# A change to a kernel

A Trainium2 kernel in Tile. Each change is traced through the code before it is run; then its result is given, and at the end why.

## The inputs

From the reference program:

~~~python
D_MODEL = 2048
BATCH = 1
SEQ = 256
DEPTH = 1
CHUNK = 64
HEAD_DIM = 128
MIX_WIDTH = D_MODEL
N_HEADS_FOX = MIX_WIDTH // (2 * HEAD_DIM)
N_HEADS_SB = MIX_WIDTH // (2 * HEAD_DIM)
WIDTH_FOX = N_HEADS_FOX * HEAD_DIM
WIDTH_SB = N_HEADS_SB * HEAD_DIM
IN_COLS = 3 * WIDTH_FOX + N_HEADS_FOX + 3 * WIDTH_SB
D_FF = ((8 * D_MODEL // 3 + 255) // 256) * 256
CONV_WIDTH = 3
Q_BLOCK = 128
EPS = 1e-6
kernel_name = "fox_stickbreak_hybrid_convffn"
_drawn_inputs = setup_inputs
def setup_inputs(seed: int = 0) -> dict:
    key = jax.random.key(seed)
    ks = jax.random.split(key, 14)
    nrm = jax.random.normal
    f32 = jnp.float32
    return {
        "x": nrm(ks[0], (BATCH, SEQ, D_MODEL), f32),
        "attn_norm": 1.0 + 0.02 * nrm(ks[1], (DEPTH, D_MODEL), f32),
        "w_in": nrm(ks[2], (DEPTH, D_MODEL, IN_COLS), f32) * D_MODEL ** -0.5,
        "b_forget": 3.0 + 0.5 * nrm(ks[3], (DEPTH, N_HEADS_FOX), f32),
        "q_norm": 1.0 + 0.02 * nrm(ks[4], (DEPTH, HEAD_DIM), f32),
        "k_norm": 1.0 + 0.02 * nrm(ks[5], (DEPTH, HEAD_DIM), f32),
        "out_norm_fox": 1.0 + 0.02 * nrm(ks[6], (DEPTH, WIDTH_FOX), f32),
        "out_norm_sb": 1.0 + 0.02 * nrm(ks[7], (DEPTH, WIDTH_SB), f32),
        "w_out": nrm(ks[8], (DEPTH, MIX_WIDTH, D_MODEL), f32) * MIX_WIDTH ** -0.5,
        "ffn_norm": 1.0 + 0.02 * nrm(ks[9], (DEPTH, D_MODEL), f32),
        "w_up": nrm(ks[10], (DEPTH, D_MODEL, 2 * D_FF), f32) * D_MODEL ** -0.5,
        "conv_w": nrm(ks[11], (DEPTH, CONV_WIDTH, 2 * D_FF), f32) * CONV_WIDTH ** -0.5,
        "conv_b": 0.02 * nrm(ks[12], (DEPTH, 2 * D_FF), f32),
        "w_down": nrm(ks[13], (DEPTH, D_FF, D_MODEL), f32) * D_FF ** -0.5,
    }
def setup_inputs(seed=0):
    import zlib
    import numpy as np
    out = dict(_drawn_inputs(seed))
    spreads = {}
    factors = {'q_norm': 6.291,
     'k_norm': 5.396,
     'out_norm_fox': 5.074,
     'out_norm_sb': 5.313,
     'ffn_norm': 4.844,
     'conv_b': 5.169}
    for name, (base, spread) in spreads.items():
        noise = np.random.default_rng([zlib.crc32(name.encode()), seed]).standard_normal(out[name].shape)
        drawn = base * np.exp(spread * noise) if base else spread * noise
        out[name] = __import__('jax').numpy.asarray(drawn.astype(out[name].dtype))
    for name, factor in factors.items():
        out[name] = (out[name] * factor).astype(out[name].dtype)
    return out
~~~

## The kernel

This version passes the check below.

~~~python
from collections import deque
from contextlib import ExitStack, nullcontext
import concourse.bass as bass
import concourse.tile as tile
from concourse import mybir
from concourse._compat import with_exitstack
F32 = mybir.dt.float32
F32R = mybir.dt.float32r
AF = mybir.ActivationFunctionType
ALU = mybir.AluOpType
AX = mybir.AxisListType
P = 128
D = 2048
S = 256
NT = S // P
KT = D // P
HD = 128
NH = 8
WF = NH * HD
IN_COLS = 6 * WF + NH
DFF = 5632
NFT = DFF // P
EPS = 1e-6
BIG = -1.0e30
QSCALE = HD ** -0.5
C_ID, C_TRI, C_ONE = (P * i for i in range(3))
C_ROW = 3 * P
R_A, R_B, R_C, R_01, R_2, R_3, R_H = 0, 1, 2, 3, 4, 5, 6
C_MF = C_ROW + R_H + NH
C_MS, C_NTRI, C_NONE = (C_MF + P * i for i in range(1, 4))
C_COLS = C_MF + 4 * P
AHEAD = 200
WINDOW = 2
FFN_PARTS = [(max(f, 0), f + 8) for f in range(-4, NFT - 4, 8)]
@with_exitstack
def hybrid_layer(
    ctx: ExitStack,
    tc: tile.TileContext,
    x: bass.AP,
    attn_norm: bass.AP,
    w_in: bass.AP,
    b_forget: bass.AP,
    q_norm: bass.AP,
    k_norm: bass.AP,
    out_norm_fox: bass.AP,
    out_norm_sb: bass.AP,
    w_out: bass.AP,
    ffn_norm: bass.AP,
    w_up: bass.AP,
    conv_w: bass.AP,
    conv_b: bass.AP,
    w_down: bass.AP,
    cst: bass.AP,
    out: bass.AP,
):
    nc = tc.nc
    act, dve = nc.scalar, nc.vector
    act.preload_act_table_set("natural_log_exp_and_others")
    xf = x.rearrange("b s d -> (b s) d")
    of = out.rearrange("b s d -> (b s) d")
    wi, wo, wu, wd = w_in[0], w_out[0], w_up[0], w_down[0]
    const = ctx.enter_context(tc.tile_pool(name="const", bufs=1))
    big = ctx.enter_context(tc.tile_pool(name="big", bufs=1))
    small = ctx.enter_context(tc.tile_pool(name="small", bufs=4))
    psa = ctx.enter_context(tc.tile_pool(name="psa", bufs=2, space=bass.MemoryType.PSUM))
    psb = ctx.enter_context(tc.tile_pool(name="psb", bufs=2, space=bass.MemoryType.PSUM))
    def f32(t):
        return t.bitcast(F32)
    NC2 = 2 * NFT
    cs = const.tile([P, C_MF], F32, name="cs")
    prow = const.tile([50, P], F32, name="prow")
    bf = const.tile([P, NH], F32, name="bf")
    x2 = big.tile([P, NT, D], F32, name="x2")
    xt = [x2[:, t, :] for t in range(NT)]
    xp = xf.rearrange("(t p) d -> p t d", p=P)
    def load_x(k, n):
        nc.sync.dma_start(x2[:, :, k * P : (k + n) * P], xp[:, :, k * P : (k + n) * P])
    with tc.high_priority(offset=AHEAD):
        load_x(0, 2)
        nc.sync.dma_start(cs[:, :P], cst[:, :P])
        nc.sync.dma_start(prow[:KT, :], attn_norm[0].rearrange("(n p) -> n p", p=P))
    ident = cs[:, C_ID : C_ID + P]
    tri = cs[:, C_TRI : C_TRI + P]
    tri_one = cs[:, C_TRI : C_TRI + 2 * P]
    ones = cs[:, C_ONE : C_ONE + P]
    def row(i):
        return cs[:, C_ROW + i : C_ROW + i + 1]
    def load_parameters(masks):
        r0 = KT
        for src, n in (
            (ffn_norm, KT), (out_norm_fox, NH), (out_norm_sb, NH), (q_norm, 1), (k_norm, 1)
        ):
            nc.sync.dma_start(prow[r0 : r0 + n, :], src[0].rearrange("(n p) -> n p", p=P))
            r0 += n
        nc.sync.dma_start(cs[:, P:], cst[:, P:C_MF])
        nc.sync.dma_start(masks, cst[:, C_MF:])
        nc.sync.dma_start(bf, b_forget.to_broadcast([P, NH]))
    def rsqrt(out_, ss, scale, n):
        a = small.tile([P, n], F32, name="rs_a", tag=f"rs_a{n}")
        y = small.tile([P, n], F32, name="rs_y", tag=f"rs_y{n}")
        u = small.tile([P, n], F32, name="rs_u", tag=f"rs_u{n}")
        dve.tensor_scalar(a, ss, scale, EPS, op0=ALU.mult, op1=ALU.add)
        act.activation(y, a, AF.Ln)
        act.activation(y, y, AF.Exp, scale=-0.5)
        dve.tensor_tensor(u, a, y, op=ALU.mult)
        dve.tensor_tensor(u, u, y, op=ALU.mult)
        dve.tensor_scalar(u, u, -0.5, 1.5, op0=ALU.mult, op1=ALU.add)
        dve.tensor_tensor(out_, y, u, op=ALU.mult)
    pcol = const.tile([P, 50], F32, name="pcol")
    ga = const.tile([P, KT], F32, name="ga")
    g_ffn = pcol[:, KT : 2 * KT]
    g_fox, g_sb = pcol[:, 2 * KT : 2 * KT + NH], pcol[:, 2 * KT + NH : 2 * KT + 2 * NH]
    g_q, g_k = pcol[:, 48:49], pcol[:, 49:50]
    def columns(dst, rows, n):
        pp = psb.tile([P, 512], F32, name="pp", tag="t")
        nc.tensor.transpose(pp[:, :n], rows, ident[:n, :n])
        dve.tensor_copy(dst, pp[:, :n])
    hT = big.tile([P, KT, 2, S], F32R, name="hT")
    def transposed_split(k, g):
        ps = psb.tile([P, 2, S], F32, name="ps_x", tag="t")
        for j in range(2):
            for t in range(NT):
                nc.tensor.transpose(
                    ps[:, j, t * P : (t + 1) * P], xt[t][:, (k + j) * P : (k + j + 1) * P], ident
                )
        for j in range(2):
            i = k + j
            act.activation(hT[:, i, 0, :], ps[:, j, :], AF.Identity, scale=g[:, i : i + 1])
            dve.scalar_tensor_tensor(
                hT[:, i, 1, :], ps[:, j, :], g[:, i : i + 1], f32(hT[:, i, 0, :]),
                op0=ALU.mult, op1=ALU.subtract,
            )
    def sums_of_squares(ss, c):
        for t in range(NT):
            junk = late.tile([P, 512], F32, name="junk", tag="raw", bufs=4)
            act.activation(junk, xt[t][:, c * 512 : (c + 1) * 512], AF.Square, accum_out=ss[:, t, c : c + 1])
    def token_factors(ss, n):
        rstd = const.tile([P, NT], F32, name=f"rstd{n}")
        ssum = small.tile([P, NT], F32, name="ssum", tag="ssum")
        dve.tensor_reduce(ssum, ss, axis=AX.X, op=ALU.add)
        rsqrt(rstd, ssum, 1.0 / D, NT)
        dg = []
        for t in range(NT):
            dg.append(small.tile([P, P], F32, name="dg", tag="dg", bufs=2))
            dve.tensor_scalar(dg[t], ident, rstd[:, t : t + 1], None, op0=ALU.mult)
        return rstd, dg
    def in_every_partition(dg, n, pool):
        R = pool.tile([P, S], F32, name=f"R{n}")
        pr = psb.tile([P, S], F32, name="pr", tag="t")
        for t in range(NT):
            nc.tensor.matmul(pr[:, t * P : (t + 1) * P], ones, dg[t], start=t == 0, stop=t == NT - 1)
        dve.tensor_copy(R, pr)
        return R
    waiting = deque()
    def step():
        for g in list(waiting)[:WINDOW]:
            if next(g, g) is g:
                waiting.remove(g)
    def finish():
        while waiting:
            step()
    def load(src, into=None):
        raw = into if into is not None else wraw.tile([P, 2048], F32, name="w_raw", tag="w_raw")
        a, b = src.shape[1:]
        nc.sync.dma_start(raw[:, : a * b].rearrange("p (a b) -> p a b", a=a), src)
        return raw
    def split(raw, a, b):
        hi = whi.tile([P, 2048], F32R, name="w_hi", tag="w_hi")
        lo = wlo.tile([P, 2048], F32R, name="w_lo", tag="w_lo")
        n = a * b
        act.copy(hi[:, :n], raw[:, :n])
        dve.tensor_tensor(lo[:, :n], raw[:, :n], f32(hi[:, :n]), op=ALU.subtract)
        return (
            hi[:, :n].rearrange("p (a b) -> p a b", a=a),
            lo[:, :n].rearrange("p (a b) -> p a b", a=a),
        )
    def weights(src, a, b):
        with tc.high_priority(offset=AHEAD):
            return split(load(src), a, b)
    def rows_of(w, k0, n, c0, cols):
        return w[k0 * P : (k0 + n) * P, c0 : c0 + cols].rearrange("(k p) c -> p k c", p=P)
    def in_three(accs, parts, n, lhs, starts, stops):
        hi, lo = parts
        order = [(i, l, hi) for i in range(n) for l in range(2)] + [(i, 0, lo) for i in range(n)]
        for j, (i, l, r) in enumerate(order):
            for t, o in enumerate(accs):
                nc.tensor.matmul(
                    o, lhs(i, l, t), r[:, i, :], start=starts and j == 0,
                    stop=stops and j == 3 * n - 1, skip_group_check=len(accs) == 1 and not starts,
                )
    def of_half(h, part, t):
        return h[:, part, t * P : (t + 1) * P]
    def token_major(lhs, w, k0, nk, c0, cols, pieces=None, before=None):
        acc = psa.tile([P, NT, 512], F32, name="acc", tag="acc")
        k = 0
        for n in pieces or [4] * (nk // 4):
            if before:
                before(k, n)
            parts = weights(rows_of(w, k0 + k, n, c0, cols), n, cols)
            in_three(
                [acc[:, t, :cols] for t in range(NT)], parts, n,
                lambda i, part, t: of_half(lhs(k + i), part, t), k == 0, k + n == nk,
            )
            k += n
            step()
        return acc
    def from_features(acc, parts, kh, n=8):
        hi, lo = parts
        for i0 in range(0, 8, n):
            for i in range(i0, i0 + n):
                k = 8 * kh + i
                for j in range(2):
                    nc.tensor.matmul(
                        acc[:, j, :], hi[:, i, j * P : (j + 1) * P],
                        hT[:, k].rearrange("p a b -> p (a b)"), start=k == 0, stop=False,
                    )
            for i in range(i0, i0 + n):
                k = 8 * kh + i
                for j in range(2):
                    nc.tensor.matmul(
                        acc[:, j, S:], lo[:, i, j * P : (j + 1) * P], hT[:, k, 0, :],
                        start=False, stop=k == KT - 1,
                    )
    def feature_major(w, c0, pool, tag):
        acc = pool.tile([P, 2, 512], F32, name="pu", tag=tag)
        for kh in range(2):
            from_features(acc, weights(rows_of(w, 8 * kh, 8, c0, 2 * P), 8, 2 * P), kh)
            step()
        return acc
    def summed(pool, acc, tag, **kw):
        t2 = pool.tile([P, 2, S], F32, name="t2", tag=tag, **kw)
        with tc.high_priority(offset=2 * AHEAD):
            act.copy(t2, acc[:, :, S:])
            dve.tensor_tensor(t2, acc[:, :, :S], t2, op=ALU.add)
        return t2
    with ExitStack() as actx:
        at = actx.enter_context(tc.tile_pool(name="at", bufs=1))
        pss = actx.enter_context(tc.tile_pool(name="pss", bufs=2, space=bass.MemoryType.PSUM))
        tmp = actx.enter_context(tc.tile_pool(name="tmp", bufs=2))
        wraw = actx.enter_context(tc.tile_pool(name="wraw", bufs=3))
        whi = actx.enter_context(tc.tile_pool(name="whi", bufs=2))
        wlo = actx.enter_context(tc.tile_pool(name="wlo", bufs=2))
        late = actx.enter_context(tc.tile_pool(name="late", bufs=1))
        def project(c0, cols, **kw):
            return token_major(lambda k: hT[:, k], wi, 0, KT, c0, cols, **kw)
        def scaled(dst, ps, t):
            act.activation(dst, ps, AF.Identity, scale=rstd1[:, t : t + 1])
        def to_heads(dst, rows, t, scale):
            ps = psb.tile([P, 4, P], F32, name="ps_h", tag="t")
            for h in range(4):
                nc.tensor.transpose(ps[:, h, :], rows[:, h * HD : (h + 1) * HD], ident)
            act.activation(dst[:, :, t * P : (t + 1) * P], ps, AF.Identity, scale=scale)
        def fox_rows(acc, dst, g):
            rows = []
            for t in range(NT):
                raw = late.tile([P, 512], F32, name="raw", tag="raw", bufs=4)
                scaled(raw, acc[:, t, :], t)
                rows.append(raw)
            for t in range(NT):
                raw = rows[t]
                r3 = raw.rearrange("p (h d) -> p h d", h=4)
                sq = late.tile([P, 512], F32, name="sq", tag="raw", bufs=4)
                dve.tensor_tensor(sq, raw, raw, op=ALU.mult)
                ss = small.tile([P, 4], F32, name="ss", tag="ss")
                dve.tensor_reduce(ss, sq.rearrange("p (h d) -> p h d", h=4), axis=AX.X, op=ALU.add)
                r = small.tile([P, 4], F32, name="r", tag="r")
                rsqrt(r, ss, 1.0 / HD, 4)
                dve.tensor_tensor(r3, r3, r.unsqueeze(2).to_broadcast([P, 4, HD]), op=ALU.mult)
            yield
            yield
            for t in range(NT):
                to_heads(dst, rows[t], t, g)
                yield
        oT = [late.tile([P, 2, S], F32R, name=f"oT{h}") for h in range(2 * NH - 4)]
        oT += [hT[:, KT - 4 + i] for i in range(4)]
        ssq = [late.tile([P, S], F32, name=f"ssq{i}") for i in range(2)]
        def attended(po, h, g, group):
            o = oT[group * NH + h]
            act.activation(o[:, 0, :], po, AF.Identity, scale=g[:, h : h + 1])
            dve.scalar_tensor_tensor(
                o[:, 1, :], po, g[:, h : h + 1], f32(o[:, 0, :]), op0=ALU.mult, op1=ALU.subtract
            )
            if h == 0:
                act.activation(ssq[group], po, AF.Square)
            else:
                sq = tmp.tile([P, S], F32, name="osq", tag="t1", bufs=3)
                act.activation(sq, po, AF.Square)
                dve.tensor_tensor(ssq[group], ssq[group], sq, op=ALU.add)
        def opening(k, n):
            if k % 4 and k > 2:
                return
            n = 2 if k < 4 else 4
            with tc.high_priority(offset=AHEAD):
                if k == 0:
                    columns(ga, prow[:KT, :], KT)
                else:
                    load_x(k, n)
                for j in range(k, k + n, 2):
                    transposed_split(j, ga)
        acc_q0 = project(0, 512, pieces=(2,) * 8, before=opening)
        masks = late.tile([P, 4 * P], F32, name="masks", tag="raw", bufs=4)
        load_parameters(masks)
        ss1 = const.tile([P, NT, 4], F32, name="ss1")
        for c in range(4):
            sums_of_squares(ss1, c)
        rstd1, dg1 = token_factors(ss1, 1)
        columns(pcol, prow, 50)
        identR = at.tile([P, P], F32R, name="identR")
        masksR = at.tile([P, 4 * P], F32R, name="masksR")
        dve.tensor_copy(identR, ident)
        dve.tensor_copy(masksR, masks)
        maskS, ntri = masksR[:, P : 2 * P], masksR[:, 2 * P :]
        mask2 = f32(masksR[:, :P]).unsqueeze(1).to_broadcast([P, 2, P])
        gq = const.tile([P, 1], F32, name="gq")
        dve.tensor_scalar(gq, g_q, QSCALE, None, op0=ALU.mult)
        def heads_tile(name):
            return at.tile([P, 4, S], F32, name=name, tag="qk", bufs=4)
        qT0 = heads_tile("qA0")
        waiting.append(fox_rows(acc_q0, qT0, gq))
        step()
        vA = at.tile([P, NT, WF], F32, name="vA")
        lf = at.tile([P, 2, NT, NH], F32, name="lf")[:, 0]
        for j in range(3):
            acc = project(2 * WF + 344 * j, 344)
            n = 344 if j < 2 else 336
            for t in range(NT):
                scaled(vA[:, t, 344 * j : 344 * j + n], acc[:, t, :n], t)
                if j == 2:
                    dve.scalar_tensor_tensor(
                        lf[:, t, :], acc[:, t, 336:344], rstd1[:, t : t + 1], bf,
                        op0=ALU.mult, op1=ALU.add,
                    )
        chi = at.tile([P, S], F32R, name="chi")
        cL = at.tile([P, S], F32R, name="cL")
        cR = at.tile([P, S], F32, name="cR")
        def gates():
            la = tmp.tile([P, NT, NH], F32, name="la", tag="la")
            act.activation(la, lf, AF.Abs)
            act.activation(la, la, AF.Exp, scale=-1.0)
            act.activation(la, la, AF.Ln, bias=1.0)
            dve.scalar_tensor_tensor(lf, lf, 0.0, la, op0=ALU.min, op1=ALU.subtract)
            lrep = tmp.tile([P, NT, 16, NH], F32, name="lrep", tag="t1", bufs=3)
            for t in range(NT):
                dve.tensor_copy(lrep[:, t], lf[:, t, :].unsqueeze(1).to_broadcast([P, 16, NH]))
            yield
            pc = psb.tile([P, 512], F32, name="pc", tag="t")
            l0 = lrep[:, 0].rearrange("p a b -> p (a b)")
            l1 = lrep[:, 1].rearrange("p a b -> p (a b)")
            nc.tensor.matmul(pc[:, :S], l0, tri_one, start=True, stop=False)
            nc.tensor.matmul(pc[:, P:S], l1, tri, start=False, stop=True)
            clo = tmp.tile([P, S], F32, name="clo", tag="t1", bufs=3)
            act.copy(chi, pc[:, :S])
            dve.tensor_tensor(clo, pc[:, :S], f32(chi), op=ALU.subtract)
            ct = tmp.tile([P, S], F32, name="ct", tag="t1", bufs=3)
            dve.tensor_scalar(ct, clo, row(R_B), row(R_C), op0=ALU.mult, op1=ALU.add)
            dve.scalar_tensor_tensor(cL, f32(chi), row(R_A), ct, op0=ALU.mult, op1=ALU.add)
            ct2 = tmp.tile([P, S], F32, name="ct2", tag="t1", bufs=3)
            dve.tensor_scalar(ct2, clo, row(R_3), row(R_01), op0=ALU.mult, op1=ALU.add)
            dve.scalar_tensor_tensor(cR, f32(chi), row(R_2), ct2, op0=ALU.mult, op1=ALU.add)
        waiting.append(gates())
        step()
        def fox_head(h, qT, kT, first):
            while any(g in waiting for g in first):
                yield
            cRh = tmp.tile([P, S], F32R, name="cRh", tag="cRh")
            dve.tensor_scalar(cRh, cR, row(R_H + h), None, op0=ALU.mult)
            yield
            ps = pss.tile([P, 3, P], F32, name="ps_s", tag="s")
            q, k = qT[:, h % 4, :], kT[:, h % 4, :]
            s0, s1 = ps[:, 0, :], ps[:, 1:3, :].rearrange("p a b -> p (a b)")
            nc.tensor.matmul(s0, q[:, :P], k[:, :P], start=True, stop=False)
            nc.tensor.matmul(s1, q[:, P:], k, start=False, stop=False)
            nc.tensor.matmul(s0, cL[:, :P], cRh[:, :P], start=False, stop=False)
            nc.tensor.matmul(s1, cL[:, P:], cRh, start=False, stop=True)
            diagonal = ps[:, 0::2, :]
            dve.tensor_tensor(diagonal, diagonal, mask2, op=ALU.add)
            nm = small.tile([P, NT], F32, name="nm", tag="nm")
            dve.tensor_reduce(nm[:, 0:1], s0, axis=AX.X, op=ALU.max, negate=True)
            dve.tensor_reduce(nm[:, 1:2], s1, axis=AX.X, op=ALU.max, negate=True)
            l = small.tile([P, NT], F32, name="l", tag="l")
            pr = tmp.tile([P, 3, P], F32, name="pr", tag="pr")
            p0, p1 = pr[:, 0, :], pr[:, 1:3, :].rearrange("p a b -> p (a b)")
            act.activation(p0, s0, AF.Exp, bias=nm[:, 0:1], accum_out=l[:, 0:1])
            act.activation(p1, s1, AF.Exp, bias=nm[:, 1:2], accum_out=l[:, 1:2])
            rl = small.tile([P, NT], F32, name="rl", tag="rl")
            dve.reciprocal(rl, l)
            dve.tensor_scalar(p0, p0, rl[:, 0:1], None, op0=ALU.mult)
            dve.tensor_scalar(p1, p1, rl[:, 1:2], None, op0=ALU.mult)
            yield
            yield
            pt = pss.tile([P, 3, P], F32, name="ps_p", tag="s")
            for i in range(3):
                nc.tensor.transpose(pt[:, i, :], pr[:, i, :], ident)
            pT = tmp.tile([P, 3, P], F32, name="pT", tag="pT")
            act.copy(pT, pt)
            yield
            po = psb.tile([P, S], F32, name="ps_o", tag="t")
            hs = slice(h * HD, (h + 1) * HD)
            nc.tensor.matmul(po, vA[:, 0, hs], pT[:, 0:2, :].rearrange("p a b -> p (a b)"), start=True, stop=False)
            nc.tensor.matmul(po[:, P:], vA[:, 1, hs], pT[:, 2, :], start=False, stop=True)
            attended(po, h, g_fox, 0)
        for half in range(2):
            if half:
                qT = heads_tile("qA1")
                waiting.append(fox_rows(project(512, 512), qT, gq))
                step()
            else:
                qT = qT0
            kT = heads_tile(f"kA{half}")
            waiting.append(fox_rows(project(WF + 512 * half, 512), kT, g_k))
            step()
            first = list(waiting)
            for h in range(4 * half, 4 * half + 4):
                waiting.append(fox_head(h, qT, kT, first))
        B0 = 3 * WF + NH
        R1 = in_every_partition(dg1, 1, at)
        R1q = at.tile([P, S], F32, name="R1q")
        dve.tensor_scalar(R1q, R1, QSCALE, None, op0=ALU.mult)
        def sb_heads(c0, scale, name):
            dst = heads_tile(name)
            for i in range(0, 4, 2):
                acc = feature_major(wi, c0 + i * P, psa, "acc")
                t2 = summed(tmp, acc, "t2", bufs=1)
                dve.tensor_tensor(
                    dst[:, i : i + 2, :], t2, scale.unsqueeze(1).to_broadcast([P, 2, S]), op=ALU.mult
                )
            return dst
        def sb_head(h, qT, kT, v):
            q, k = qT[:, h % 4, :], kT[:, h % 4, :]
            ps = pss.tile([P, 3, P], F32, name="ps_z", tag="s")
            z0, z1 = ps[:, 0:2, :].rearrange("p a b -> p (a b)"), ps[:, 2, :]
            zz = ps.rearrange("p a b -> p (a b)")
            mm = nc.tensor.matmul
            mm(z0, k[:, :P], q, start=True, stop=False)
            mm(z1, k[:, P:], q[:, P:], start=False, stop=False)
            mm(ps[:, 0, :], identR, maskS, start=False, stop=False)
            mm(z1, identR, maskS, start=False, stop=True)
            e = tmp.tile([P, 3 * P], F32, name="e", tag="pr")
            act.activation(e, zz, AF.Abs)
            act.activation(e, e, AF.Exp, scale=-1.0)
            act.activation(e, e, AF.Ln, bias=1.0)
            sp = tmp.tile([P, 3 * P], F32, name="sp", tag="sp", bufs=1)
            dve.scalar_tensor_tensor(sp, zz, 0.0, e, op0=ALU.max, op1=ALU.add)
            sps = tmp.tile([P, 2, 3 * P], F32R, name="sps", tag="sps")
            act.copy(sps[:, 0, :], sp)
            dve.tensor_tensor(sps[:, 1, :], sp, f32(sps[:, 0, :]), op=ALU.subtract)
            yield
            for i in range(2):
                s = sps[:, i, :]
                mm(z0, ntri[:, :P], s[:, : 2 * P], start=False, stop=False, skip_group_check=True)
                mm(ps[:, 1, :], ntri[:, P:], s[:, 2 * P :], start=False, stop=False, skip_group_check=True)
                mm(z1, ntri[:, :P], s[:, 2 * P :], start=False, stop=i == 1, skip_group_check=True)
            w = tmp.tile([P, 3, P], F32, name="w", tag="pT")
            act.activation(w, ps, AF.Exp)
            yield
            po = psb.tile([P, S], F32, name="ps_o", tag="t")
            hs = slice((h % 4) * HD, (h % 4 + 1) * HD)
            mm(po, v[:, 0, hs], w[:, 0:2, :].rearrange("p a b -> p (a b)"), start=True, stop=False)
            mm(po[:, P:], v[:, 1, hs], w[:, 2, :], start=False, stop=True)
            attended(po, h, g_sb, 1)
        for half in range(2):
            qT = sb_heads(B0 + 512 * half, R1q, f"qB{half}")
            kT = sb_heads(B0 + WF + 512 * half, R1, f"kB{half}")
            v = at.tile([P, NT, 512], F32, name=f"vB{half}", tag="vB", bufs=1)
            acc = project(B0 + 2 * WF + 512 * half, 512)
            for t in range(NT):
                scaled(v[:, t, :], acc[:, t, :], t)
            for h in range(4 * half, 4 * half + 4):
                waiting.append(sb_head(h, qT, kT, v))
        ss2 = const.tile([P, NT, 4], F32, name="ss2")
        def next_rows(c):
            for k in range(4 * c, 4 * c + 4, 2):
                transposed_split(k, g_ffn)
            yield
        for group in range(2):
            rg = const.tile([P, NT], F32, name=f"rg{group}")
            if group == 1:
                finish()
            for c in range(4):
                acc = token_major(lambda k: oT[group * NH + k], wo, group * NH, NH, 512 * c, 512)
                if c == 0:
                    pg = psb.tile([P, NT], F32, name="pg", tag="t")
                    for t in range(NT):
                        nc.tensor.matmul(
                            pg[:, t : t + 1], ssq[group][:, t * P : (t + 1) * P], ones[:, 0:1],
                            start=t == 0, stop=t == NT - 1,
                        )
                    rsqrt(rg, pg, 1.0 / WF, NT)
                for t in range(NT):
                    xs = xt[t][:, c * 512 : (c + 1) * 512]
                    dve.scalar_tensor_tensor(
                        xs, acc[:, t, :], rg[:, t : t + 1], xs, op0=ALU.mult, op1=ALU.add
                    )
                if group == 1:
                    sums_of_squares(ss2, c)
                    waiting.append(next_rows(c))
    rstd2, dg2 = token_factors(ss2, 2)
    ccol = const.tile([P, 4, NC2], F32, name="ccol")
    wlo = ctx.enter_context(tc.tile_pool(name="wlo2", bufs=3))
    whi = ctx.enter_context(tc.tile_pool(name="whi2", bufs=3))
    wraw = ctx.enter_context(tc.tile_pool(name="wraw2", bufs=4))
    wsum = ctx.enter_context(tc.tile_pool(name="wsum", bufs=1))
    ff = ctx.enter_context(tc.tile_pool(name="ff", bufs=2))
    fu = ctx.enter_context(tc.tile_pool(name="fu", bufs=1))
    psf = ctx.enter_context(tc.tile_pool(name="psf", bufs=2, space=bass.MemoryType.PSUM))
    crow = ff.tile([NC2, 4, P], F32, name="crow", tag="val", bufs=1)
    nc.sync.dma_start(crow[:, :3, :], conv_w[0].rearrange("w (n p) -> n w p", p=P))
    nc.sync.dma_start(crow[:, 3, :], conv_b[0].rearrange("(n p) -> n p", p=P))
    up = [fu.tile([P, 2, 2 + S], F32, name=f"up{i}") for i in range(2)]
    for u in up:
        dve.memset(u[:, :, 0:2], 0.0)
    tokens = []
    def parameters():
        tokens.append(in_every_partition(dg2, 2, const))
        pc = psb.tile([P, 4, NC2], F32, name="pcc", tag="t")
        for i in range(4):
            nc.tensor.transpose(pc[:, i, :], crow[:, i, :], ident[:NC2, :NC2])
        dve.tensor_copy(ccol, pc)
    steps = []
    def new_step(load, sums, prepare, matmuls, follow=None):
        steps.append((load, sums, prepare, matmuls, follow))
    class Part:
        def __init__(self, f_lo, f_hi):
            self.f_lo, self.f_hi = f_lo, f_hi
            self.pairs, self.gates, self.sums = [], [], []
            self.done = 0
    def convolved(ps, f0, tag, bufs):
        u = up[f0 // 2 % 2 ^ (f0 >= NFT)]
        yield
        t2 = ff.tile([P, 2, S], F32, name="t2", tag="t2")
        act.copy(t2, ps[:, :, S:])
        dve.tensor_tensor(t2, ps[:, :, :S], t2, op=ALU.add)
        R = tokens[0].unsqueeze(1).to_broadcast([P, 2, S])
        dve.tensor_tensor(u[:, :, 2:], t2, R, op=ALU.mult)
        yield
        yield
        a = ff.tile([P, 2, S], F32, name=tag, tag=tag, bufs=bufs)
        taps = [ff.tile([P, 2, S], F32, name="tap", tag="t2") for _ in range(2)]
        for j in range(2):
            f = f0 + j
            act.activation(
                a[:, j, :], u[:, j, 2:], AF.Identity,
                scale=ccol[:, 2, f : f + 1], bias=ccol[:, 3, f : f + 1],
            )
        for w in range(2):
            for j in range(2):
                f = f0 + j
                act.activation(
                    taps[w][:, j, :], u[:, j, w : w + S], AF.Copy, scale=ccol[:, w, f : f + 1]
                )
        yield
        for tap in taps:
            dve.tensor_tensor(a, a, tap, op=ALU.add)
        return a
    def gate_follows(part, ps, f0):
        a = yield from convolved(ps, f0, "gate", 4)
        yield
        act.activation(a, a, AF.Silu)
        part.gates.append(a)
    T5, S2, S4, T7 = (0, 1), (1, 1), (1, 0), (0, 0)
    def val_follows(part, ps, f0):
        a = yield from convolved(ps, NFT + f0, "val", 1)
        gate = part.gates[(f0 - part.f_lo) // 2]
        dve.tensor_tensor(gate, gate, a, op=ALU.mult)
        yield
        g2 = ff.tile([P, 2, 2, S], F32R, name="g2", tag="g2", bufs=7)
        act.copy(g2[:, 0], gate)
        yield
        dve.tensor_tensor(g2[:, 1], gate, f32(g2[:, 0]), op=ALU.subtract)
        part.pairs.append(g2)
        half = len(part.gates) // 2
        if f0 == part.f_hi - 2:
            both = [(part.gates[n], part.gates[n + half]) for n in range(half)]
            for g1, g2 in both:
                a11, a21 = g1[:, :, :P], g1[:, :, P:]
                a12, a22 = g2[:, :, :P], g2[:, :, P:]
                dve.tensor_tensor(a11, a11, a21, op=ALU.subtract)
                dve.tensor_tensor(a21, a21, a22, op=ALU.subtract)
                dve.scalar_tensor_tensor(a22, a11, -1.0, a22, op0=ALU.mult, op1=ALU.subtract)
                dve.tensor_tensor(a12, a12, a22, op=ALU.add)
            yield
            for gs in both:
                s = ff.tile([P, 2, 2, 2, S], F32R, name="s", tag="s")
                for i, g in enumerate(gs):
                    act.copy(s[:, 0, i], g)
                part.sums.append(s)
            yield
            for s, gs in zip(part.sums, both):
                for i, g in enumerate(gs):
                    dve.tensor_tensor(s[:, 1, i], g, f32(s[:, 0, i]), op=ALU.subtract)
    def up_pieces(part, f0, follows):
        c0 = f0 * P + (DFF if follows is val_follows else 0)
        cell = []
        def piece(kh):
            mem = {}
            def loads():
                mem["raw"] = load(rows_of(wu, 8 * kh, 8, c0, 2 * P))
            def prepare():
                mem["parts"] = split(mem["raw"], 8, 2 * P)
            def matmuls():
                if kh == 0:
                    cell.append(psa.tile([P, 2, 512], F32, name="pu", tag="acc"))
                from_features(cell[0], mem["parts"], kh, 8 if c0 else 4)
            new_step(loads, None, prepare, matmuls, (lambda: follows(part, cell[0], f0)) if kh else None)
        piece(0)
        yield
        piece(1)
        yield
    def added(c, ps, t, op=ALU.add, final=False):
        xs = xt[t][:, c : c + 512]
        dve.tensor_tensor(xs, xs, ps, op=op)
        if final:
            nc.sync.dma_start(of[t * P : (t + 1) * P, c : c + 512], xs)
        yield
    def down_in_seven(part, c0, final=False):
        nk = (part.f_hi - part.f_lo) // 2
        w11, w12, w21, w22 = (
            rows_of(wd, part.f_lo + nk * h, nk, c0 + i * 512, 512) for h in range(2) for i in range(2)
        )
        mem = {}
        def of_pairs(h, t):
            return lambda i, p, _: part.pairs[(nk * h + i) // 2][:, p, i % 2, t * P : (t + 1) * P]
        def of_sums(q):
            n, t = q
            return lambda i, p, _: part.sums[i // 2][:, p, n, i % 2, t * P : (t + 1) * P]
        def plus(into, src):
            nc.gpsimd.dma_start(
                mem[into][:, : nk * 512].rearrange("p (a b) -> p a b", a=nk), src, accum_op=ALU.add
            )
        def product(bank, new, lhs, weights, to, op=ALU.add, load_=None, sums=None, then=None):
            t, h = to
            def loads():
                for name, src in load_ or ():
                    mem[name] = load(src)
            def prepare():
                mem["parts", bank, to] = split(mem[weights], nk, 512)
                if then:
                    then()
            def matmuls():
                if new:
                    pool, tag = (psf, "a") if bank == "bank_a" else (psb, "t")
                    mem[bank] = pool.tile([P, 512], F32, name=bank, tag=tag)
                in_three([mem[bank]], mem["parts", bank, to], nk, lhs(), new, True)
            done = mem["done", to] = mem.get(("done", to), to == (1, 0)) + 1
            new_step(
                loads, sums, prepare, matmuls,
                lambda: added(c0 + 512 * h, mem[bank], t, op, final and done == 2),
            )
        def sum_of(a, b, into, then=None):
            def sums():
                if into not in mem:
                    mem[into] = wsum.tile([P, 2048], F32, name="w_sum", tag="w_sum")
                w, x, y = (mem[m][:, : nk * 512] for m in (into, a, b))
                dve.tensor_tensor(w, x, y, op=ALU.add)
                if then:
                    then()
            return sums
        product("bank_a", True, lambda: of_pairs(0, 0), "11", (0, 0), load_=[("11", w11)])
        yield
        product("bank_c", True, lambda: of_pairs(1, 0), "21", (0, 0), load_=[("21", w21)])
        yield
        product("bank_b", True, lambda: of_sums(T5), "w", (1, 1), load_=[("12", w12)], sums=sum_of("11", "12", "w", lambda: plus("12", w22)))
        yield
        product("bank_a", False, lambda: of_sums(S2), "w", (0, 1), ALU.subtract, [("22", w22)], sum_of("w", "22", "w"), lambda: plus("w", w21))
        yield
        product("bank_a", False, lambda: of_sums(T7), "12", (1, 1), ALU.subtract)
        yield
        product("bank_b", False, lambda: of_sums(S4), "22", (0, 1))
        yield
        product("bank_a", False, lambda: of_pairs(1, 1), "w", (1, 0))
        yield
    def down_plain(part, c, final=False):
        n = (part.f_hi - part.f_lo) // 4
        cell = []
        def piece(kh):
            mem = {}
            def loads():
                mem["raw"] = load(rows_of(wd, part.f_lo + 4 * kh, 4, c, 512))
            def prepare():
                mem["parts"] = split(mem["raw"], 4, 512)
            def matmuls():
                if kh == 0 and final:
                    acc = psa.tile([P, NT, 512], F32, name="acc", tag="acc")
                    cell.extend(acc[:, t, :] for t in range(NT))
                elif kh == 0:
                    cell.extend(psf.tile([P, 512], F32, name="bank_a", tag="a") for _ in range(NT))
                in_three(
                    cell, mem["parts"], 4,
                    lambda i, p, t: of_half(part.pairs[2 * kh + i // 2][:, :, i % 2], p, t),
                    kh == 0, kh == n - 1,
                )
            def follow():
                for t in range(NT):
                    yield from added(c, cell[t], t, final=final)
            new_step(loads, None, prepare, matmuls, follow if kh == n - 1 else None)
        for kh in range(n):
            piece(kh)
            yield
    last = None
    for f_lo, f_hi in FFN_PARTS:
        part = Part(f_lo, f_hi)
        pieces = [
            p for f in range(f_lo, f_hi, 2) for follows in (gate_follows, val_follows)
            for p in [up_pieces(part, f, follows)] * 2
        ]
        behind = deque(g for c in (0, 1024) for g in [down_in_seven(last, c)] * 7 if last)
        for i, piece in enumerate(pieces):
            next(piece)
            if i >= 16 - 14 and behind:
                next(behind.popleft())
        last = part
    for c in (0, 1024):
        halves = [down_plain(last, c + i * 512, final=True) for i in range(2)]
        for g in halves + halves:
            next(g)
    ctx.enter_context(
        tc.manual_schedule(
            engines={mybir.EngineType.PE, mybir.EngineType.DVE, mybir.EngineType.Activation, mybir.EngineType.SP}
        )
    )
    LOAD, SUM, SPLIT = 6, 4, 2
    following = []
    def follow():
        following[:] = [g for g in following if next(g, g) is not g]
    for n in range(-LOAD, len(steps) + 8):
        def at(ahead, what):
            if 0 <= n + ahead < len(steps) and steps[n + ahead][what]:
                return steps[n + ahead][what]()
        with tc.high_priority(offset=2 * AHEAD) if n < 0 else nullcontext():
            at(LOAD, 0)
            follow()
            at(SPLIT, 2)
            follow()
            at(SUM, 1)
            at(0, 3)
            if n >= 0:
                step()
            if n == 1:
                parameters()
            follows = at(0, 4)
            if follows:
                following.append(follows)
def _constants():
    import numpy as np
    c = np.zeros((P, C_COLS), np.float32)
    i, j = np.arange(P)[:, None], np.arange(P)[None, :]
    c[:, C_ID : C_ID + P] = i == j
    c[:, C_TRI : C_TRI + P] = i <= j
    c[:, C_ONE : C_ONE + P] = 1.0
    c[:, C_NTRI : C_NTRI + P] = np.where(i >= j, -1.0, 0.0)
    c[:, C_NONE : C_NONE + P] = -1.0
    c[:, C_MF : C_MF + P] = np.where(j > i, BIG, 0.0)
    c[:, C_MS : C_MS + P] = np.where(i >= j, BIG, 0.0)
    p = np.arange(P)
    r = c[:, C_ROW:C_MF]
    r[:, R_A] = p < 8
    r[:, R_B] = (p >= 8) & (p < 16)
    r[:, R_C] = (p >= 16) & (p < 32)
    r[:, R_01] = p < 16
    r[:, R_2] = np.where((p >= 16) & (p < 24), -1.0, 0.0)
    r[:, R_3] = np.where((p >= 24) & (p < 32), -1.0, 0.0)
    for h in range(NH):
        r[:, R_H + h] = (p % NH == h) & (p < 32)
    return c
_INS = [
    "x", "attn_norm", "w_in", "b_forget", "q_norm", "k_norm", "out_norm_fox", "out_norm_sb",
    "w_out", "ffn_norm", "w_up", "conv_w", "conv_b", "w_down",
]
_OUTS = [((1, S, D), "float32")]
def kernel(**inputs):
    import numpy as _np
    import concourse.bacc as _bacc
    import concourse.tile as _tile
    from concourse import mybir as _mybir
    from concourse.bass_utils import run_bass_kernel_spmd as _run
    nc = _bacc.Bacc("TRN2", target_bir_lowering=False, num_devices=1)
    given = {name: _np.ascontiguousarray(inputs[name]) for name in _INS}
    given["cst"] = _constants()
    arrays, args = {}, []
    for name, a in given.items():
        arrays[f"in_{name}_dram"] = a
        args.append(nc.dram_tensor(f"in_{name}_dram", a.shape, _mybir.dt.from_np(a.dtype), kind="ExternalInput").ap())
    for i, (shape, dtype) in enumerate(_OUTS):
        dt = _mybir.dt.from_np(_np.dtype(dtype))
        args.append(nc.dram_tensor(f"out_{i}_dram", shape, dt, kind="ExternalOutput").ap())
    with _tile.TileContext(nc) as tc:
        hybrid_layer(tc, *args)
    r = _run(nc, [arrays], core_ids=[0])
    got = tuple(r.results[0][f"out_{i}_dram"] for i in range(len(_OUTS)))
    return got[0]
~~~

## The check

Each version is built for the chip and then run in the instruction-level simulator with its race detector on. The run must end, and the outputs must be finite and agree with the reference within bounds. A version can fail by a data race, a semaphore race, a deadlock, NaN or inf, wrong values, a read of memory that it has not written, or a refusal by the build. The simulator fills memory that was never written with NaN and refuses most reads of bytes that still belong to an earlier tile. Tile gives a tile its slot at its first write; tiles of one tag take their slots in the order in which the code first writes them, while other ready work may be reordered; a deadlock over slots is found when the kernel is built.

## Change 1, to the kernel above

~~~diff
--- before.py
+++ after.py
@@ -31,7 +31,7 @@
 C_COLS = C_MF + 4 * P
 AHEAD = 200
 WINDOW = 2
-FFN_PARTS = [(max(f, 0), f + 8) for f in range(-4, NFT - 4, 8)]
+FFN_PARTS = [(f, min(f + 8, NFT)) for f in range(0, NFT, 8)]
 @with_exitstack
 def hybrid_layer(
     ctx: ExitStack,
@@ -569,7 +569,7 @@
         dve.tensor_tensor(g2[:, 1], gate, f32(g2[:, 0]), op=ALU.subtract)
         part.pairs.append(g2)
         half = len(part.gates) // 2
-        if f0 == part.f_hi - 2:
+        if f0 == part.f_hi - 2 and part.f_hi < NFT:
             both = [(part.gates[n], part.gates[n + half]) for n in range(half)]
             for g1, g2 in both:
                 a11, a21 = g1[:, :, :P], g1[:, :, P:]
@@ -669,50 +669,47 @@
         yield
         product("bank_a", False, lambda: of_pairs(1, 1), "w", (1, 0))
         yield
-    def down_plain(part, c, final=False):
-        n = (part.f_hi - part.f_lo) // 4
+    def down_plain(part, c):
         cell = []
-        def piece(kh):
+        n = part.f_hi - part.f_lo
+        def piece(k):
             mem = {}
             def loads():
-                mem["raw"] = load(rows_of(wd, part.f_lo + 4 * kh, 4, c, 512))
+                mem["raw"] = load(rows_of(wd, part.f_lo + k, 2, c, 512))
             def prepare():
-                mem["parts"] = split(mem["raw"], 4, 512)
+                mem["parts"] = split(mem["raw"], 2, 512)
             def matmuls():
-                if kh == 0 and final:
-                    acc = psa.tile([P, NT, 512], F32, name="acc", tag="acc")
-                    cell.extend(acc[:, t, :] for t in range(NT))
-                elif kh == 0:
-                    cell.extend(psf.tile([P, 512], F32, name="bank_a", tag="a") for _ in range(NT))
+                if k == 0:
+                    cell.append(psa.tile([P, NT, 512], F32, name="acc", tag="acc"))
                 in_three(
-                    cell, mem["parts"], 4,
-                    lambda i, p, t: of_half(part.pairs[2 * kh + i // 2][:, :, i % 2], p, t),
-                    kh == 0, kh == n - 1,
+                    [cell[0][:, t, :] for t in range(NT)], mem["parts"], 2,
+                    lambda i, p, t: of_half(part.pairs[k // 2][:, :, i], p, t), k == 0, k == n - 2,
                 )
             def follow():
                 for t in range(NT):
-                    yield from added(c, cell[t], t, final=final)
-            new_step(loads, None, prepare, matmuls, follow if kh == n - 1 else None)
-        for kh in range(n):
-            piece(kh)
-            yield
-    last = None
+                    yield from added(c, cell[0][:, t, :], t, final=True)
+            new_step(loads, None, prepare, matmuls, follow if k == n - 2 else None)
+        for k in range(0, n, 2):
+            piece(k)
+            yield
+    behind = deque()
     for f_lo, f_hi in FFN_PARTS:
         part = Part(f_lo, f_hi)
         pieces = [
             p for f in range(f_lo, f_hi, 2) for follows in (gate_follows, val_follows)
             for p in [up_pieces(part, f, follows)] * 2
         ]
-        behind = deque(g for c in (0, 1024) for g in [down_in_seven(last, c)] * 7 if last)
         for i, piece in enumerate(pieces):
             next(piece)
-            if i >= 16 - 14 and behind:
-                next(behind.popleft())
-        last = part
-    for c in (0, 1024):
-        halves = [down_plain(last, c + i * 512, final=True) for i in range(2)]
-        for g in halves + halves:
-            next(g)
+            for _ in range(int(i > 0) if len(pieces) < 16 else int(i > 1)):
+                if behind:
+                    next(behind.popleft())
+        if f_hi < NFT:
+            behind.extend(g for c in (0, 1024) for g in [down_in_seven(part, c)] * 7)
+    plain = [down_plain(part, c) for c in range(0, D, 512)]
+    for c in (None, 0, None, 1, None, 0, None, 1, None, 2, None, 3, None, 2, 3):
+        next(behind.popleft() if c is None else plain[c])
+    assert not behind
     ctx.enter_context(
         tc.manual_schedule(
             engines={mybir.EngineType.PE, mybir.EngineType.DVE, mybir.EngineType.Activation, mybir.EngineType.SP}
~~~

### Trace

1. Hunks in order.
 - `FFN_PARTS`: old (0,4),(4,12)…(36,44); new (0,8),(8,16),(16,24),(24,32),(32,40),(40,44). Touches the number of `gate`, `g2` and `s` tiles per part.
 - `val_follows`: the Strassen block is skipped when `part.f_hi` is 44.
 - `down_plain`: 2-tile pieces, always in `psa` tag "acc", always `final=True`.
 - Main loop: `behind` is carried across parts; a short part pops from i=1.
 - Tail: a fixed interleave of seven `None` entries and eight plain pieces, then an assert.

2. Does the emission order add up? Part 0 has 16 pieces with `behind` empty, then gains 14. Parts 1 to 4 pop at i=2..15, 14 each, and refill with 14. The last part has 8 pieces and pops at i=1..7, leaving 7. The tail tuple holds None seven times and each of 0,1,2,3 twice. `down_plain` yields at k=0 and k=2, so two calls each. `assert not behind` holds.

3. Step numbers in the last part, with B its first piece: p0 B, p1 B+1, q0 B+2, p2 B+3, q1 B+4, p3 B+5, q2 B+6, p4 B+7, q3 B+8, p5 B+9, q4 B+10, p6 B+11, q5 B+12, p7 B+13, q6 B+14. The tail is q7 +15, plain0 +16, q8 +17, plain1 +18, q9 +19, plain0 +20, q10 +21, plain1 +22, q11 +23, plain2 +24, q12 +25, plain3 +26, q13 +27, plain2 +28, plain3 +29.

4. Are `pairs` and `sums` filled before they are indexed? Two `follow()` calls run per step. For a val at step V, calls 1,2 fall in V+1, calls 3,4 in V+2, calls 5,6 in V+3, call 7 (`part.pairs.append`) and call 8 (`part.sums.append`) in V+4 before the matmuls, and call 9 (`s[:, 1]`) in V+5. From part 0 to part 1 there is no product after V: p0 V+1, p1 V+2, p2 V+3, q0 V+4, q1 V+6, q2 V+8. q0 reads pairs 0 and 1, q1 pairs 2 and 3, q2 the sums. All are present. From part 4 to the last part, V=B-2, so q0 is V+4 and q2 is V+8. The earlier pop is therefore just late enough. For val 42, V=B+13, so pairs[1] exists at +17, and plain0's k=2 runs at +20.

5. Tag "gate" has `bufs=4`, and part 0 now fills all four, where formerly it used two. Gate 8 comes from p1 at V+2; its call 4 writes `a` at V+4 in the second `follow()`. The old gates[0] is still read by call 8 in that same pass, earlier on ScalarE, and by call 9 on VectorE at V+5. So ScalarE stalls on a VectorE subtract that stands later in the code. Is this a cycle? That subtract needs `s[:, 0]`, whose `act.copy` precedes the stalled activation, because the val generator is first in `following`.

6. VectorE work ahead of that subtract must also clear. It is the split for V+6, whose ScalarE half precedes the stall, and the sum for V+8, done at V+4. The sum reads raws "11" and "12". "12" is loaded at V+2 behind "11", p3, "21", p4 in a 4-slot `wraw`; it takes p3's slot, released by the split at V+3. None of it needs the stalled activation. Gate 8's VectorE add is call 5 at V+5, after call 9 in list order. No cycle.

7. Would the builder accept a first write that stands before the old tile's last reader? In part 0 every step loads. `at(LOAD, 0)` for n+6 precedes the split of n+2, so five raws are wanted in four slots, and that stood in the passing code too. The per-engine argument of step 6 is what closes this, though manual scheduling's internals are not printed. From part 1 on, q13 lies between V and p0, so call 4 lands at V+5, second pass, after call 9.

8. Is `w` overwritten too soon? `sum_of("w","22","w")` for q3 runs at q3-4, and q2's split of `w` at q2-2. With q3=q2+2 these share an iteration, and SPLIT comes before SUM. The gaps are B+6/B+8 and +19/+21, so the rule is kept. Only q6 and q7 are adjacent. The new `w_sum` for q9 is written at +15; the old one is split for q6 at +12. Accumulating DMA `plus("w")` follows the split at q3-2, and `w` is next read at q6-2, on a tracked dependency. The Trainium skill's DMA page asks that an accumulate wait on other accesses of its bytes; it touches one tile, on which Tile orders every access.

9. Raw slots in the tail: "12" is held from load to the split at +21, "22" to +23, "11" to the sum at +15. When "22" must arrive, for the sum at +17, live raws are "12", +18, +20 and "22": four at most, and +18 is released at +16. In the handover to the last part, the previous "22" is split at B-5 and "11" loaded at B-4. It fits.

10. PSUM: `psa` 4 banks, `psb` 2, `psf` 2. plain0 at +16 takes the slot of p4/p5, read at B+10. plain1 at +18 takes that of p6/p7, read at B+14. plain2 at +24 needs plain0's, whose two `added` calls run at +21; plain3 at +26 needs plain1's, read at +23. `bank_a` for q7 at +15 uses the second `psf` slot while q6's is read. The PSUM page states that the first matmul clears bits over its whole bank; plain0 and plain1 are open together, but in four separate banks, and `start` is `k == 0` with j=0 only.

11. g2 has 7 slots: part 4's four pairs plus the last part's two make 6. `s` has two: part 4's sums are read through q12, and the last part writes none. The last val writes g2 fully (`g2[:, 0]`, `g2[:, 1]`) before the skipped block.

12. Plain indices: `rows_of(wd, 40 + k, 2, c, 512)` gives [128,2,512], 1024 elements of 2048; `split(...,2,512)` agrees. `pairs[k // 2][:, :, i]` is [P,2,256]; `of_half` takes part p and 128 tokens. k=0 gives features 40 and 41, k=2 gives 42 and 43. With nk=4, `down_in_seven` covers f_lo..f_lo+7. All 44 are covered once.

13. Is an output stored before its last addition? For c=0 and 512, part 4 ends with q6 at +14; the stores come at +21 and +23. For c=1024, q13's `added` comes at +28 and plain2's at +29; c=1536 is stored at +30. The loop runs to `len(steps) + 8`.

14. Precision: Strassen now covers 40 feature tiles rather than 36, with the same hi/lo splits, a negligible shift. SBUF tags do not grow.

15. Weighing: counts, slots, order and indices close. The riskiest new access is gate 8's first write into gates[0]'s slot, closed by call 9's subtract depending only on earlier `act.copy(s[:, 0, i], g)`. The remaining doubt is the builder's handling of that stall. The forecast is a pass.

Verdict before the run: it passes the check (chance of passing: 85 in 100).

### Result

The version passed the check.

## Why change 1 passed

A near version deadlocked:

~~~text
DeadlockException: Deadlock detected!
Tile w_raw_8991 (needed by I-8992, InstDMACopy from kernel.py::165) is waiting for a slot of tag 'w_raw' (without tag= or offset=, a tile's tag is its name) of pool 'wraw2' (bufs=4); all of that tag's slots are held by w_raw_8807, w_raw_8828, w_raw_8940, w_raw_8969.
Tile s_8953 (needed by I-8954, InstTensorCopy from kernel.py::585) is waiting for a slot of tag 's' (without tag= or offset=, a tile's tag is its name) of pool 'ff' (bufs=2); all of that tag's slots are held by s_8484, s_8487.
If the tiles on a line above must be live at the same time, raise bufs= for their tag or give some of them another tag.
[cut]
~~~

From that version to this one (the hunks that bear on the fault; 2 others are left out):

~~~diff
--- before.py
+++ after.py
@@ -570,5 +570,5 @@
         part.pairs.append(g2)
         half = len(part.gates) // 2
-        if f0 == part.f_hi - 2:
+        if f0 == part.f_hi - 2 and part.f_hi < NFT:
             both = [(part.gates[n], part.gates[n + half]) for n in range(half)]
             for g1, g2 in both:
~~~

The easiest place to break is the two-slot tag "s". The change leaves seven of part 4's products queued after the last part's pieces, and the four of them that read `of_sums` (T5, S2, T7, S4) come at +19, +21, +23 and +25. Without the guard, `val_follows` for tiles 42 and 43 would first write a new `s` at +17, its eighth call, while both slots still hold part 4's sums. The line that prevents this is `if f0 == part.f_hi - 2 and part.f_hi < NFT:`; the last part goes through `down_plain`, which reads only `part.pairs`.

The near version lacks that condition. The hunks that set its order of steps are not printed, so its step numbers cannot be recounted. In the order printed here the unguarded `act.copy(s[:, 0, i], g)` would stand at +17, and the last reader of the old sums, at +25, has its weights split on ScalarE at +23, behind the stalled copy. The message shows the same wait: `s_8953` waits, with the slots held by `s_8484` and `s_8487`. The `w_raw_8991` wait is likely a consequence, since raws are freed by the stalled splits. The rule comes from the code's order and the message.

The original kernel ran the block in its last part too, but `behind` was emptied within each part: the last sums product preceded the final val.

On a chip. No chip run of this version is shown, and a pass in the simulator leaves that open.

The trace in hindsight. Step 11 decides the case: "`s` has two: part 4's sums are read through q12, and the last part writes none". It closes the risk in one line without running the cycle that the missing guard would cause. The step numbers recount correctly: q12 at +25, q13 at +27, the last val at B+13. Step 15 ranks gate 8's slot as riskiest, whereas the near version failed on "s"; that near fault is absent here. Step 7 rests on unprinted behaviour of manual scheduling; the pass settles that doubt for this order, and agrees with the raw-slot count of step 9.

To carry over. When products of an earlier part are deferred past a later part's follow-up work under a manual schedule, compare each tag's next first write with the last reader of its held slots, and check whether that reader's operands are prepared behind the write on the same engine.
